# A change to a kernel

A Trainium2 kernel in Tile. Each change is traced through the code before it is run; then its result is given, and at the end why.

## The inputs

From the reference program:

~~~python
D_MODEL = 1024
BATCH = 1
SEQ = 2048
DEPTH = 2
DEC_BATCH = 8
DEC_SEQ = 4
PAST_LEN = 4096
PAGE_SIZE = 128
N_A_LAYERS = DEPTH // 2
N_B_LAYERS = DEPTH - N_A_LAYERS
EXPAND = 2
BRANCH_WIDTH = EXPAND * D_MODEL
A_HEADS = 4
A_KEY_WIDTH = D_MODEL // 2
A_HEAD_DK = A_KEY_WIDTH // A_HEADS
A_HEAD_DV = BRANCH_WIDTH // A_HEADS
A_GATE_RANK = 16
A_GATE_NORMALIZER = 16.0
A_CHUNK = 64
A_IN_WIDTH = 2 * A_KEY_WIDTH + 2 * BRANCH_WIDTH + A_GATE_RANK
B_HEAD_DIM = 64
B_HEADS = BRANCH_WIDTH // B_HEAD_DIM
B_KV_HEADS = 4
B_GROUP = B_HEADS // B_KV_HEADS
B_KV_WIDTH = B_KV_HEADS * B_HEAD_DIM
B_IN_WIDTH = 2 * BRANCH_WIDTH
WINDOW = 128
SWA_BLOCK = 128
ROPE_THETA = 10000.0
RMS_EPS = 1e-6
kernel_name = 'yoco_gla_swa_sink_decoder_step'
_drawn_inputs = setup_inputs
def setup_inputs(seed: int = 0) -> dict:
    key = jax.random.key(seed)
    ks = jax.random.split(key, 24)
    def nrm(k, shape, scale):
        return jax.random.normal(k, shape, jnp.float32) * scale
    win_buf = min(WINDOW, PAST_LEN)
    return {
        'x_prompt': nrm(ks[0], (BATCH, SEQ, D_MODEL), 1.0),
        'x_sample': nrm(ks[1], (DEC_BATCH, DEC_SEQ, D_MODEL), 1.0),
        'state_gla': nrm(ks[2], (N_A_LAYERS, DEC_BATCH, A_HEADS, A_HEAD_DK, A_HEAD_DV), 0.5),
        'cache_swa_k': nrm(ks[3], (DEC_BATCH, win_buf, B_KV_HEADS, B_HEAD_DIM), 1.0),
        'cache_swa_v': nrm(ks[4], (DEC_BATCH, win_buf, B_KV_HEADS, B_HEAD_DIM), 1.0),
        'a_norm': 1.0 + nrm(ks[5], (N_A_LAYERS, D_MODEL), 0.02),
        'a_w_in': nrm(ks[6], (N_A_LAYERS, D_MODEL, A_IN_WIDTH), D_MODEL ** -0.5),
        'a_w_gate2': nrm(ks[7], (N_A_LAYERS, A_GATE_RANK, A_KEY_WIDTH), A_GATE_RANK ** -0.5),
        'a_b_gate': nrm(ks[8], (N_A_LAYERS, A_KEY_WIDTH), 0.1),
        'a_out_norm': 1.0 + nrm(ks[9], (N_A_LAYERS, A_HEAD_DV), 0.02),
        'a_w_out': nrm(ks[10], (N_A_LAYERS, BRANCH_WIDTH, D_MODEL), BRANCH_WIDTH ** -0.5),
        'kv_norm': 1.0 + nrm(ks[11], (D_MODEL,), 0.02),
        'w_k': nrm(ks[12], (D_MODEL, B_KV_WIDTH), D_MODEL ** -0.5),
        'w_v': nrm(ks[13], (D_MODEL, B_KV_WIDTH), D_MODEL ** -0.5),
        'k_norm': 1.0 + nrm(ks[14], (B_HEAD_DIM,), 0.02),
        'b_norm': 1.0 + nrm(ks[15], (N_B_LAYERS, D_MODEL), 0.02),
        'b_w_in': nrm(ks[16], (N_B_LAYERS, D_MODEL, B_IN_WIDTH), D_MODEL ** -0.5),
        'b_q_norm': 1.0 + nrm(ks[17], (N_B_LAYERS, B_HEAD_DIM), 0.02),
        'b_sinks': nrm(ks[18], (N_B_LAYERS, B_HEADS), 0.5),
        'b_w_out': nrm(ks[19], (N_B_LAYERS, BRANCH_WIDTH, D_MODEL), BRANCH_WIDTH ** -0.5),
    }
def setup_inputs(seed=0):
    import zlib
    import numpy as np
    out = dict(_drawn_inputs(seed))
    spreads = {}
    factors = {'a_out_norm': 5.524,
     'kv_norm': 2.755,
     'k_norm': 2.936,
     'b_norm': 8.0,
     'b_q_norm': 8.0,
     'b_sinks': 58.857}
    for name, (base, spread) in spreads.items():
        noise = np.random.default_rng([zlib.crc32(name.encode()), seed]).standard_normal(out[name].shape)
        drawn = base * np.exp(spread * noise) if base else spread * noise
        out[name] = __import__('jax').numpy.asarray(drawn.astype(out[name].dtype))
    for name, factor in factors.items():
        out[name] = (out[name] * factor).astype(out[name].dtype)
    return out
~~~

## The kernel

This version passes the check below. Parts that the changes do not touch are left out, as marked.

~~~python
from contextlib import ExitStack
import numpy as np
import concourse.bass as bass
import concourse.tile as tile
from concourse import mybir
from concourse.masks import make_identity
F32 = mybir.dt.float32
F16 = mybir.dt.float16
BF16 = mybir.dt.bfloat16
U8 = mybir.dt.uint8
AF = mybir.ActivationFunctionType
ALU = mybir.AluOpType
AX = mybir.AxisListType
PSUM = bass.MemoryType.PSUM
DRAM = bass.MemoryType.DRAM
P = 128
D = 1024
SEQ = 2048
NCH = SEQ // P
NBL = 4
KT = D // P
AH, DK, DV = 4, 128, 512
RANK = 16
HD = 64
NKV = 4
GRP = 8
NS, TS = 8, 4
# ... lines 28 to 34 left out
SW = 1024.0
# ... lines 36 to 38 left out
SOG = 16.0
OSC = 1.0 / (SOG * SW)
# ... lines 41 to 43 left out
NW = 12
# ... lines 45 to 49 left out
PR = (1, 4, 2, 0)
class Ctx:
    pass
def build(tc, i, o):
    nc = tc.nc
    ctx = ExitStack()
    with ctx:
        cp = ctx.enter_context(tc.tile_pool(name="cp", bufs=1))
        sb = ctx.enter_context(tc.tile_pool(name="sb", bufs=2))
        ps = ctx.enter_context(tc.tile_pool(name="ps", bufs=1, space=PSUM))
        dr = ctx.enter_context(tc.tile_pool(name="dr", bufs=1, space=DRAM))
        _body(tc, nc, cp, sb, ps, dr, i, o)
def _body(tc, nc, cp, sb, ps, dr, i, o):
    uniq = [0]
    def nm(s):
        uniq[0] += 1
        return f"{s}_{uniq[0]}"
    def T(tag, shape, dt, bufs=None):
        return sb.tile(shape, dt, tag=tag, name=nm(tag), **({} if bufs is None else {"bufs": bufs}))
    def PT(tag, shape, dt=F32, bufs=1):
        return ps.tile(shape, dt, tag=tag, name=nm(tag), bufs=bufs)
# ... lines 71 to 73 left out
    def order(x):
        if pin[0] and pin[1] is not None:
# ... lines 76 to 82 left out
    def later(dst, src, q=nc.sync):
        tc.keep_in_program_order(q.dma_start(dst, src))
# ... lines 85 to 103 left out
    def gain(t, src, load):
        load(t, src.rearrange("(k p) -> p k", p=P))
        dve.tensor_scalar(t, t, SW, None, ALU.mult)
    gs_a, gs_kv, gs_b = (C(n, [P, KT], F32) for n in ("gsa", "gskv", "gsb"))
    gs_o = C("gso", [P, 4], F32)
    gain(gs_a, i["a_norm"][0], nc.scalar.dma_start)
    kvS = C("kvS", [SMP, 2, NKV, HD], F32)
    hsd = dr.tile([SMP, D], F32, tag="hsd", name="hsd")
# ... lines 112 to 117 stand in the diff
        done = 0
        for n, f in enumerate(main):
            f()
            upto = len(fill) * (n + 1) // len(main)
            for g in fill[done:upto]:
                g()
            done = upto
        for g in fill[done:]:
            g()
    def run(steps):
        for f in steps:
            f()
    def mix(a, b):
        out = []
        weave([lambda f=f: out.append(f) for f in a], [lambda f=f: out.append(f) for f in b])
        return out
    def behind(steps, n):
# ... lines 135 to 137 left out
        return [lambda f=f: one(f) for f in steps]
    def rsqrt(ss, n, a, b, k=1, r=None):
        m = T("rs_m", [P, 8], F32, 4)
        r = T("rs_r", [P, 8], F32, 6) if r is None else r
        pool.tensor_scalar(m[:n, :k], ss, a, b, ALU.mult, ALU.add)
        pool.tensor_tensor(r[:n, :k], m[:n, :k], mhalf[:n, :k], ALU.pow)
        return r
    def split(dst, src, sc=None, eng=dve):
        hi, lo = dst
        if sc is None:
# ... lines 148 to 152 left out
    class Unit:
# ... lines 154 to 156 left out
        def steps(self):
            if self.pre is not None:
                return [self.fetch]
            return [lambda half=half: self.load(half) for half in range(2)]
        def convert(self, half, dst):
# ... lines 162 to 164 left out
            for n, (off, w, src) in enumerate(self.parts):
                if self.groups:
                    g, z = self.groups, len(self.parts)
                    to = raw.rearrange("p (g z d) -> p z g d", z=z, g=g)[:, n]
                    nc.sync.dma_start(to, src[half * P : (half + 1) * P].rearrange("p (g d) -> p g d", g=g))
                    continue
                nc.sync.dma_start(
                    raw.rearrange("p (k c) -> p k c", c=ncol)[:, :, off : off + w],
                    src[half * nk * P : (half + 1) * nk * P].rearrange("(k p) c -> p k c", p=P),
                )
            if gs is None:
                split((dst(0), dst(1)), raw, SW)
                return
            for n in range(nk):
                d = slice(n * ncol, (n + 1) * ncol)
                k = self.kts[half * nk + n]
                split((dst(0)[:, d], dst(1)[:, d]), raw[:, d], gs[:, k : k + 1])
        def load(self, half):
            if self.t is None:
                self.t = T("W", [P, 2, 1024], F16, NW)
            self.convert(half, lambda hl: self.t[:, hl, half * 512 : half * 512 + 512])
        def prepare(self):
            uniq[0] += 1
            self.pre = dr.tile([P, 2, 1024], F16, tag=f"pre{uniq[0]}", name=f"pre{uniq[0]}")
            def one(half):
                t = T("pst", [P, 2, 512], F16, 2)
                self.convert(half, lambda hl: t[:, hl])
                nc.gpsimd.dma_start(self.pre[:, :, half * 512 : half * 512 + 512], t)
            return behind([lambda half=half: one(half) for half in range(2)], 200)
        def fetch(self):
            self.t = T("W", [P, 2, 1024], F16, NW)
            nc.sync.dma_start(self.t, self.pre)
        def __call__(self, k, hl, s):
            return self.t.rearrange("p z (k c) -> p z k c", c=self.ncol)[:, hl, k, s]
    ALL = slice(0, None)
    class Cols:
        def __init__(self, w, c0, ncol, gs, ng):
            self.per = 1024 // ncol
            self.units = []
            for u in range(w.shape[0] // P // self.per):
                k0 = u * self.per
                self.units.append(Unit([(0, ncol, w[k0 * P : (k0 + self.per) * P, c0 : c0 + ncol])], ncol, gs, [(k0 + n) % ng for n in range(self.per)]))
        def steps(self):
            return [f for u in self.units for f in u.steps()]
        def prepare(self):
            return [f for u in self.units for f in u.prepare()]
        def __call__(self, kt, hl, s=ALL):
            return self.units[kt // self.per](kt % self.per, hl, s)
        def cols(self, n):
            return [lambda kt, hl, x=x: self(kt, hl, slice(x * P, (x + 1) * P)) for x in range(n)]
    PASSES = ((0, 0), (0, 1), (1, 0))
    def proj_steps(out, lhs, rhs, nk, per=4):
        todo = [(k, n, a, b) for k in range(nk) for n, (a, b) in enumerate(PASSES)]
        box = []
        def step(part):
            if not box:
                box.append(out())
# ... lines 222 to 228 stand in the diff
        if both:
            junk = T("S", [P, 512], F32, 1)
            dve.tensor_tensor_reduce(junk, xh[1], xh[1], 1.0, 0.0, ALU.mult, ALU.add, ss[:, 1:2])
        else:
            act(junk[:n], xh[1], AF.Square, accum_out=ss[:n, 1:2])
        dve.tensor_tensor(ss[:n, 2:3], ss[:n, 0:1], ss[:n, 1:2], ALU.add)
        r = rsqrt(ss[:n, 2:3], n, 1.0 / D / SU / SU, EPS / SU / SU)
        xt = [T("ogT", [P, D], F16, 2) for _ in range(2)]
        for half in range(2):
            cs = slice(half * 512, half * 512 + 512)
            if both is None:
                pool.tensor_scalar(xh[half], xh[half], r[:n, 0:1], None, ALU.mult)
                split((xt[0][:n, cs], xt[1][:n, cs]), xh[half], eng=pool)
# ... lines 242 to 248 stand in the diff
    nc.scalar.dma_start(wg_raw, i["a_w_in"][0, :, 5120:5136].rearrange("(k p) c -> p k c", p=P))
    wg = T("ogTs", [P, KT, 6 * RANK], F16, 1)
    w2 = T("w2", [6 * RANK, 512], F16, 1)
    gl = T("gl", [6 * RANK, NBL, 512], F16, 1)
    gls = C("gls", [6 * RANK, SMP], F16)
    def split_wg():
        pool.tensor_tensor(wg_raw, wg_raw, gs_a.unsqueeze(2).to_broadcast([P, KT, RANK]), ALU.mult)
        pool.tensor_copy(wg[:, :, :RANK], wg_raw)
# ... lines 257 to 259 left out
    def load_w2():
# ... lines 261 to 264 left out
        lo = slice(2 * RANK, 4 * RANK)
        dve.scalar_tensor_tensor(w2[lo], raw[lo], SW, w2[lo], ALU.mult, ALU.subtract)
    def glow(u, n, dst):
        pg = PT("tr", [P, 512], bufs=2)
        for k in range(KT):
            for b in range(2):
                mm(pg[: 6 * RANK, :n], wg[:, k, :], u[:, k, b, :], start=k == 0 and b == 0, stop=k == KT - 1 and b == 1)
        act(dst, pg[: 6 * RANK, :n], AF.Copy, scale=DESC * SQ)
        lo = slice(4 * RANK, 6 * RANK)
        dve.scalar_tensor_tensor(dst[lo], pg[lo, :n], DESC * SQ, dst[lo], ALU.mult, ALU.subtract)
    def logs(g, h, n, mask, bt):
        pz = PT("tr", [P, 512], bufs=2)
        mm(pz[:, :n], w2[:, h * P : (h + 1) * P], g, start=True, stop=True)
        t = T("E", [P, 512], F32, 2)
# ... lines 279 to 282 left out
        z = T("E", [P, 512], F32, 2)
        dve.tensor_scalar(z[:, :n], pz[:, :n], bgate[:, AH + h : AH + h + 1], 0.0, ALU.add, ALU.min)
        dve.scalar_tensor_tensor(z[:, :n], z[:, :n], sc, t[:, :n], ALU.mult, ALU.subtract)
        dve.tensor_tensor_scan(bt[:, :n], mask, z[:, :n], 0.0, ALU.mult, ALU.add)
    def u_steps(j):
        def chunk(c):
            if j > 0:
                t = T("W", [P, D], F32, NW)
                xh = [t[:, :512], t[:, 512:]]
            else:
                xh = [T("v", [P, 512], F32, 4) if c > 1 else T(tag, [P, 512], F32, 2) for tag in ("st", "sth")]
            for half in range(2):
                nc.sync.dma_start(xh[half], i["x_prompt"][0, j * 512 + c * P : j * 512 + (c + 1) * P, half * 512 : half * 512 + 512])
            norm_T(xh, P, lambda hl: uT[j][:, :, hl, c * P : (c + 1) * P], j == 0)
        return behind([lambda c=c: chunk(c) for c in range(4)], 20 if j > 0 else 0)
    def glow_u(j):
        glow(uT[j], 512, gl[:, j])
    xs_in = i["x_sample"].flatten_outer_dims()
    def us_step():
        t = T("W", [SMP, D], F32, NW)
        nc.sync.dma_start(t, xs_in)
        xh = [t[:, :512], t[:, 512:]]
        norm_T(xh, SMP, lambda hl: uTs[:, :, hl, :])
# ... lines 306 to 308 left out
    def head_weights(h):
# ... lines 310 to 314 left out
        w.q = lambda kt, hl: w.qk[kt // 4](kt % 4, hl, slice(0, P))
        w.k = lambda kt, hl: w.qk[kt // 4](kt % 4, hl, slice(P, 2 * P))
        w.v = Cols(w_in, 1024 + h * DV, 512, gs_a, KT)
        w.g = Cols(w_in, 3072 + h * DV, 512, gs_a, KT)
        return w
    class Blk:
        def __init__(self, h, j, w):
            self.h, self.j, self.w = h, j, w
            self.v, self.sg = {}, {}
        def qk_steps(self):
            out = []
            for w, at in ((self.w.q, "q"), (self.w.k, "k")):
                st, box = proj_steps(lambda: PT("pj", [P, 512], bufs=2), w, lambda k, b: uT[self.j][:, k, b, :], KT)
                def fin(at=at, box=box):
                    t = T(at + "T", [P, 512], F32, 1)
                    act(t, box[0], AF.Copy, scale=DESC * SQ)
                    setattr(self, at, t)
                out += st + [fin]
            def lg():
                self.bt = T("bt", [P, 512], F32, 2)
                logs(gl[:, self.j], self.h, 512, rmask, self.bt)
# ... lines 336 to 338 left out
        def qk_first(self):
            pt = [PT("pj", [P, 512], bufs=2) for _ in range(2)]
            def chunk(c):
                s = slice(c * P, (c + 1) * P)
                for w, t in zip((self.w.q, self.w.k), pt):
                    for k in range(KT):
                        for n, (a, b) in enumerate(PASSES):
                            mm(t[:, s], w(k, a), uT[0][:, k, b, s], start=k == 0 and n == 0, stop=k == KT - 1 and n == 2)
            def fin():
                for at, t in zip("qk", pt):
                    x = T(at + "T", [P, 512], F32, 1)
                    act(x, t, AF.Copy, scale=DESC * SQ)
                    setattr(self, at, x)
                self.bt = T("bt", [P, 512], F32, 2)
                logs(gl[:, 0], self.h, 512, rmask, self.bt)
            return [lambda c=c: chunk(c) for c in range(4)], fin
        def vg_steps(self, c, which_=(0, 1)):
            out = []
            for which in which_:
                w = (self.w.v, self.w.g)[which]
                st, box = proj_steps(lambda: PT("pj", [P, 512], bufs=2), lambda k, a: uT[self.j][:, k, a, c * P : (c + 1) * P], w, KT)
                def fin(which=which, box=box):
                    if which == 0:
                        v = T("v", [P, 2, 512], F16, 4)
                        split((v[:, 0], v[:, 1]), box[0], DESC * SQ)
                        self.v[c] = v
                    else:
                        s = T("sg", [P, 512], F32, 4)
                        act(s, box[0], AF.Tanh, scale=0.5 * DESC)
                        dve.scalar_tensor_tensor(s, s, 1.0, box[0], ALU.add, ALU.mult)
                        self.sg[c] = s
                out += st + [fin]
            return out
        def level_steps(self):
            def diag():
                S = self.S = T("S", [P, 512], F32, 1)
                Sv = S.rearrange("p (c t) -> p c t", t=P)
                E = T("E", [P, 512], F32, 2)
                dve.tensor_tensor(E, self.q, self.k, ALU.mult)
                X = T("X", [P, 2, 512], F16, 2)
# ... lines 379 to 384 left out
            def level(li, m):
                bt, S, qT, kT = self.bt, self.S, self.q, self.k
# ... lines 387 to 389 left out
                E = T("E", [P, 512], F32, 2)
# ... lines 391 to 403 left out
                X = T("X", [P, 2, 512], F16, 2)
# ... lines 405 to 444 left out
        def chunk_steps(self, c):
            s = slice(c * P, (c + 1) * P)
            h, j = self.h, self.j
            first = j == 0 and c == 0
            last = j == NBL - 1 and c == 3
            box = {}
            def kv():
# ... lines 452 to 471 left out
            def upd():
                sn = box["sn"]
                if last:
                    fin = T("E", [P, 512], F32, 2)
# ... lines 476 to 491 left out
    def spill_og(og, dst, h, eng):
        ot = T("ogT", [P, 2, 512], F16, 2)
        split((ot[:, 0], ot[:, 1]), og, eng=eng)
        nc.sync.dma_start(dst[:, :, h * 512 : (h + 1) * 512], ot)
    def sproj_steps(tiles, nk, act_hi_lo):
        box = []
# ... lines 498 to 510 left out
        def total(dst, x0, x1, scale):
            for a in range(x0, x1, 1):
                if a == x0 or a % 8 == 0:
                    b = min(x1, a // 8 * 8 + 8)
                    src = box[a // 8][:, a % 8 : b - a // 8 * 8]
                    d = dst[:, a - x0 : b - x0]
                    act(d, src[:, :, 1], AF.Copy, scale=scale)
                    dve.scalar_tensor_tensor(d, src[:, :, 0], scale, d, ALU.mult, ALU.add)
        return [lambda x=x, w=w: one(x, w) for x, w in enumerate(tiles)], total
    def silu2(g):
        t = T("sq2", [P, 4, SMP], F32, 1)
        act(t, g, AF.Tanh, scale=0.5 * DESC)
        dve.scalar_tensor_tensor(g, t, 1.0, g, ALU.add, ALU.mult)
    ogTs = [None]
    class SampleA:
        def __init__(self, h, w):
            self.h, self.w = h, w
        def proj_steps(self):
            w = self.w
            st, total = sproj_steps([w.q, w.k] + w.v.cols(4) + w.g.cols(4), KT, lambda: uTs)
            def fin():
                self.qkv = T("sqk", [P, 6, SMP], F32, 1)
                total(self.qkv, 0, 6, DESC * SQ)
                self.sg = T("ssg", [P, 4, SMP], F32, 1)
                total(self.sg, 6, 10, 1.0)
                silu2(self.sg)
            if self.h == 0:
                st.append(lambda: glow(uTs, SMP, gls))
            return st + [fin]
        def steps(self):
# ... lines 541 to 548 left out
            def diag():
                if h == 0:
                    ogTs[0] = T("ogTs", [P, 16, 2, SMP], F16, 1)
                bx["bt"] = T("sbt", [P, SMP], F32, 1)
                logs(gls, h, SMP, rms, bx["bt"])
                qs, ks = self.qkv[:, 0, :], self.qkv[:, 1, :]
                S = bx["S"] = T("S", [96, SMP], F32, 1)
                X0 = dup3(T("ssm", [P, 2, 3, SMP], F16, 1), ks)
                X1 = dup3(T("sq2", [P, 2, 3, SMP], F16, 1), qs)
                pd = PT("lev", [P, 512])
                for n, (a, b) in enumerate(PASSES):
                    mm(pd[:96, :SMP], f(X0, a), X1[:, b, 0, :], start=n == 0, stop=n == 2)
                dve.tensor_tensor(S, pd[:96, :SMP], id3, ALU.mult)
            def level(li, m):
                bt, S = bx["bt"], bx["S"]
                qs, ks = self.qkv[:, 0, :], self.qkv[:, 1, :]
                vw = lambda t: vw_(t, m)
                btv = vw(bt)
                ref = btv[:, :, 0, m - 1 : m].to_broadcast([P, SMP // 2 // m, m])
                E = T("k1", [P, SMP], F32, 2)
                Ev = vw(E)
                dve.tensor_tensor(Ev[:, :, 0, :], ref, btv[:, :, 0, :], ALU.subtract)
                dve.tensor_tensor(Ev[:, :, 1, :], btv[:, :, 1, :], ref, ALU.subtract)
                act(E, E, AF.Exp, scale=1.0 / 16)
                dve.tensor_tensor(Ev[:, :, 0, :], Ev[:, :, 0, :], vw(ks)[:, :, 0, :], ALU.mult)
                dve.tensor_tensor(Ev[:, :, 1, :], Ev[:, :, 1, :], vw(qs)[:, :, 1, :], ALU.mult)
                X = dup3(T("ssm", [P, 2, 3, SMP], F16, 1), E)
                pl = PT("lev", [P, 512])
                pv = pl[:96, :16].rearrange("p (B m) -> p B m", m=m)
                for n, (a, b) in enumerate(PASSES):
                    mm(pv, f(X, a), vw(X[:, b, 0, :])[:, :, 1, :], start=n == 0, stop=n == 2)
                dve.copy_predicated(vw(S)[:, :, 1, :], lvs[:, li, :].rearrange("p (B m) -> p B m", m=m), pv)
            def mid():
                bt, S = bx["bt"], bx["S"]
# ... lines 583 to 587 left out
                act(E0, bt, AF.Exp, scale=1.0 / 16)
# ... lines 589 to 596 left out
            def stack():
                bt = bx["bt"]
# ... lines 599 to 601 left out
                dve.tensor_tensor(b3(E1), b3(bt)[:, :, TS - 1 : TS].to_broadcast([P, NS, TS]), b3(bt), ALU.subtract)
# ... lines 603 to 607 left out
                pk = PT("tr", [96, P], bufs=2)
                pv_ = PT("tr", [96, 512], bufs=2)
                z3 = lambda t: t.rearrange("p z t -> p (z t)")
                tp(pk, z3(E3), idf)
                for x in range(4):
                    tp(pv_[:, x * P : (x + 1) * P], z3(vd[:, x]), idf)
                kst = bx["kst"] = T("sV", [96, P], F16, 1)
                act(kst, pk, AF.Copy)
                dve.tensor_tensor(kst[32:64], pk[32:64], kst[32:64], ALU.subtract)
                vst = bx["vst"] = T("ke", [96, 512], F16, NG)
                act(vst, pv_, AF.Copy)
                dve.tensor_tensor(vst[64:96], pv_[64:96], vst[64:96], ALU.subtract)
# ... lines 620 to 629 stand in the diff
                    mm(bx["po"], bx["qm"][:, a, b, :], sh[:, z], start=False, stop=b == NS - 1 and n == 2)
                km = T("skn", [96, P], F16, 2)
                dve.tensor_scalar(km, bx["kst"], bm[:, b : b + 1], None, ALU.mult)
                pkv = PT("kv", [P, 512])
# ... lines 634 to 640 stand in the diff
                ob = T("pst", [SMP, 512], F32, 2)
                ss = T("ss", [P, 3], F32, 4)
                act(ob, po, AF.Square, accum_out=ss[:SMP, 0:1])
                k2 = (2.0 / (DESC * SOG)) ** 2
                r = rsqrt(ss[:SMP, 0:1], SMP, k2 / DV, k2 * EPS * OA * OA * DK)
                dve.tensor_scalar(ob, po, r[:SMP, 0:1], None, ALU.mult)
                pt = PT("tr", [P, 4, SMP], bufs=2)
                for x in range(4):
                    tp(pt[:, x, :], ob[:, x * P : (x + 1) * P], idf[:SMP, :SMP])
                sg = self.sg
                dve.tensor_tensor(sg, pt, sg, ALU.mult)
                split((ogTs[0][:, h * 4 : h * 4 + 4, 0, :], ogTs[0][:, h * 4 : h * 4 + 4, 1, :]), sg)
            return [diag, lambda: level(0, 2), lambda: level(1, 1), mid, stack] + [lambda b=b: seq(b) for b in range(NS)] + [fin]
    def out_w(w, half, gs):
        return Cols(w, half * 512, 512, gs, 4)
    class KV(Cols):
        def __init__(self):
            self.per = 2
            kv = NKV * HD
            rows = [slice(u * 2 * P, (u + 1) * 2 * P) for u in range(KT // 2)]
            self.units = [Unit([(0, kv, i["w_k"][x]), (kv, kv, i["w_v"][x])], 2 * kv, gs_kv, [2 * u, 2 * u + 1], NKV) for u, x in enumerate(rows)]
    kvw = KV()
    class GroupW:
        def __init__(self, g):
            self.kv = [kvw] if g == 0 else []
            self.q = Cols(i["b_w_in"][0], g * 512, 512, gs_b, KT)
            self.g = Cols(i["b_w_in"][0], BW + g * 512, 512, gs_b, KT)
        def steps(self):
            return [f for w in self.kv + [self.q, self.g] for f in w.steps()]
        def prepare(self):
            return [f for w in self.kv + [self.q, self.g] for f in w.prepare()]
    gw = [GroupW(g) for g in range(NKV)]
    wob = [out_w(i["b_w_out"][0], half, None) for half in range(2)]
    prep = [f for w in gw + wob for f in w.prepare()]
    def some(n=2):
        out = prep[:n]
        del prep[:n]
        return out
    def rope_table(n, w, hf):
        H2 = HD // 2
        N2 = NCH // 2
# ... lines 682 to 691 left out
    hw = {0: head_weights(0)}
    cur = Blk(0, 0, hw[0])
    qk_chunk, qk_fin = cur.qk_first()
    first = u_steps(0)
    qkw = [f for u in hw[0].qk for f in u.steps()]
    run([first[0]] + qkw[:2] + [first[1]] + qkw[2:] + first[2:4])
    split_wg()
    run(hw[0].v.steps())
    load_w2()
    bgate = C("bgate", [P, 2 * AH], F32)
    later(bgate[:, :AH], i["a_b_gate"][0].rearrange("(h p) -> p h", p=P))
    dve.tensor_scalar(bgate[:, AH:], bgate[:, :AH], SQ * SW, None, ALU.mult)
    run(qk_chunk + [lambda: glow_u(0), qk_fin])
    u1 = u_steps(1)
    run(u1)
    lvm = T("lvm", [P, 7, 256], U8, 1)
    f = T("pst", [P, 7, 64], F32, 2)
    later(f, i["c_lvl"])
# ... lines 710 to 716 stand in the diff
    samp = None
    sparts = []
    for n, (h, j) in enumerate(blocks):
        nxt = None
        if n + 1 < len(blocks):
            h2, j2 = blocks[n + 1]
            nxt = Blk(h2, j2, hw[h2])
        side = []
        if n == 0:
            side = u_steps(2)
        elif n == 1:
            side = u_steps(3) + [us_step]
        lv = nxt.level_steps() if nxt else []
        last = j == NBL - 1
        late = j == 0 and h > 0
        if n > 0:
            weave(cur.vg_steps(0, (0,) if late else (0, 1)), prev_tail)
        if last:
            samp = SampleA(h, cur.w)
            for f in samp.proj_steps():
                f()
        if nxt:
            for f in nxt.qk_steps():
                f()
        if late:
            weave(cur.vg_steps(0, (1,)), [])
# ... lines 743 to 757 stand in the diff
                    for u in hw[h + 1].qk:
                        for f in u.steps():
                            f()
            sparts = []
        if n == 0:
            gain(gs_o, i["a_out_norm"][0], later)
            gain(gs_kv, i["kv_norm"], later)
            gain(gs_b, i["b_norm"][0], later)
# ... lines 766 to 776 left out
            for x_, g in enumerate((i["b_q_norm"][0], i["k_norm"])):
# ... lines 778 to 806 left out
            psk = PT("tr", [P, NKV], bufs=2)
# ... lines 808 to 810 left out
        prev_tail = cur.chunk_steps(3) + (nxt.decay_steps() if nxt else [])
        if j == NBL - 1:
            sparts = samp.steps()
            prev_tail += sparts[:4]
            del sparts[:4]
            if nxt is None:
                prev_tail += sparts
        cur = nxt
# ... lines 819 to 839 stand in the diff
            t = T("ssg", [P, 4, SMP], F32, 1)
            total(t, 0, 4, OSC)
            pt = PT("tr", [SMP, 512], bufs=2)
            for x in range(4):
# ... lines 844 to 865 stand in the diff
        nc.sync.dma_start(xr, xs_in[:, cs])
        h = T("st", [SMP, 512], F32, 2)
        dve.tensor_tensor(h, pt, xr, ALU.add)
        nc.sync.dma_start(hsd[:, cs], h)
        if half == 1:
# ... lines 871 to 883 stand in the diff
        hs = [sh[0], sh[1], H2]
        eng.tensor_tensor(t1, src, ct.unsqueeze(1).to_broadcast(sh), ALU.mult)
        eng.tensor_tensor(t2[:, :, :H2], src[:, :, H2:], st[:, :H2].unsqueeze(1).to_broadcast(hs), ALU.mult)
        eng.tensor_tensor(t2[:, :, H2:], src[:, :, :H2], st[:, H2:].unsqueeze(1).to_broadcast(hs), ALU.mult)
    h3 = lambda t: t.rearrange("p (h d) -> p h d", d=HD)
    Vall = T("rmask", [P, NV, 2, HD], F16, 1)
    Vt = [Vall[:, n] for n in range(NV)]
    Kd = [dr.tile([P, NKV, 2, P], F16, tag=f"Kd{c}", name=f"Kd{c}") for c in range(NCH)]
    Vd = [dr.tile([P, NKV, 2, HD], F16, tag=f"Vd{c}", name=f"Vd{c}") for c in range(NCH)]
    skvd = dr.tile([P, NKV, SMP], F32, tag="skvd", name="skvd")
# ... lines 894 to 896 left out
    class BBlk:
# ... lines 898 to 900 left out
        def steps(self):
            g, c, w = self.g, self.c, self.w
            u = uT[c // 4]
            ts = slice((c % 4) * P, (c % 4 + 1) * P)
            lhs = lambda k, a: u[:, k, a, ts]
            qst, qb = proj_steps(lambda: PT("pj", [P, 512], bufs=2), lhs, w.q, KT, 2)
            if g == 0:
                kst, kb = proj_steps(lambda: PT("tr", [P, 512], bufs=2), lhs, kvw, KT, 2)
            else:
                kst, kb = [], []
            gst, gb = proj_steps(lambda: PT("tr" if g else "pj", [P, 512], bufs=2), lhs, w.g, KT, 2)
            def q_norm():
                ss = T("ss9", [P, 8], F32, 2)
                sq = T("E", [P, 512], F32, 2)
                act(sq, qb[0], AF.Square)
                dve.tensor_reduce(ss, h3(sq), AX.X, ALU.add)
# ... lines 917 to 922 left out
                pool.tensor_tensor(q1, q1, q2, ALU.add)
            def k_load():
                n = 4 if g == 0 else 2
                self.rt = T("bt", [P, 4, HD], F32, 2)
                nc.sync.dma_start(self.rt[:, :n], rtd[:, c, :n])
            def k_norm():
# ... lines 929 to 932 left out
                jk = T("E", [P, 512], F32, 2)
                act(f3(jk[:, : NKV * HD]), pk, AF.Square)
                dve.tensor_reduce(ssk[:, :NKV], f3(jk[:, : NKV * HD]), AX.X, ALU.add)
# ... lines 936 to 939 left out
                k3 = T("E", [P, 512], F32, 2)
# ... lines 941 to 944 left out
                pool.tensor_tensor(t1, t1, t2, ALU.add)
                if c == NCH - 1:
                    nc.sync.dma_start(o["ckp"][0], t1)
                    vf = T("E", [P, 512], F32, 2)[:, : NKV * HD]
# ... lines 949 to 953 left out
            def k_fetch():
                V = Vt[(g * NCH + c) % NV]
# ... lines 956 to 960 left out
            def gate():
                sg = self.sg = T("sg", [P, 512], F32, 4)
                act(sg, gb[0], AF.Tanh, scale=0.5 * DESC)
                dve.scalar_tensor_tensor(sg, sg, 1.0, gb[0], ALU.add, ALU.mult)
            def q_split():
# ... lines 966 to 968 left out
                Q = self.Q = T("X", [P, GRP, P], F16, 2)
                nc.sync.dma_start(Q, Qs.rearrange("p h a d -> p (h a d)"), transpose=True)
            def both(f, *gs):
# ... lines 972 to 976 left out
            if g == 0:
                head = [both(kst[0], k_load)] + kst[1:-1] + [both(kst[-1], k_norm)] + qst[:KL] + [both(qst[KL], k_fetch)] + qst[KL + 1 : -1]
            else:
                head = [both(qst[0], k_load)] + qst[1:KL] + [both(qst[KL], k_fetch)] + qst[KL + 1 : -1]
            return head + [both(qst[-1], q_norm)] + gst[:QL] + [both(gst[QL], q_split)] + gst[QL + 1 : -1] + [both(gst[-1], gate)]
        def attend_steps(self):
# ... lines 983 to 1036 left out
            def first():
# ... lines 1038 to 1045 left out
    class SampleB:
        def __init__(self, g, w):
            self.g, self.w = g, w
        def proj_steps(self):
            w = self.w
            first = [x for v in w.kv for x in v.cols(NKV)]
            st, total = sproj_steps(w.q.cols(4) + w.g.cols(4) + first, KT, lambda: uTs)
            def fin():
                if first:
                    t = T("sq1", [P, NKV, SMP], F32, 1)
                    total(t, 8, 12, 1.0)
                    nc.sync.dma_start(skvd, t)
                self.qk = T("sqk", [P, 5, SMP], F32, 1)
                nc.sync.dma_start(self.qk[:, 0, :], skvd[:, self.g])
                total(self.qk[:, 1:], 0, 4, 1.0)
                self.sg = T("ssg", [P, 4, SMP], F32, 1)
                total(self.sg, 4, 8, 1.0)
                silu2(self.sg)
            return st + [fin]
        def steps(self):
# ... lines 1066 to 1069 left out
            def norm():
# ... lines 1071 to 1078 left out
                kv = bx["kv"] = T("skv", [N, P], F32, 1)
# ... lines 1080 to 1082 left out
            def square():
                kv, qr = bx["kv"], bx["qr"]
# ... lines 1085 to 1093 left out
            def norm_k():
                kv, rk = bx["kv"], bx["rk"]
# ... lines 1096 to 1104 left out
                split((Vn[:N, 0], Vn[:N, 1]), kv[:, HD:], DESC * VB)
                KK = bx["KK"] = T("sKK", [N, 2, HD], F16, 1)
                split((KK[:, 0], KK[:, 1]), kr, eng=pool)
            def norm_q():
# ... lines 1109 to 1113 left out
                pool.tensor_tensor(q1, q1, q2, ALU.add)
# ... lines 1115 to 1121 left out
            def norm_2():
                Qh, KK = bx["Qh"], bx["KK"]
                pK = PT("tr", [P, N], F16, bufs=2)
# ... lines 1125 to 1127 left out
                pQ = PT("tr", [P, GRP, N], F16, bufs=2)
# ... lines 1129 to 1132 left out
            def norm_3():
                QL = bx["QLs"]
                pL = PT("tr", [HD, GRP, N], F16, bufs=2)
# ... lines 1136 to 1140 left out
            def cache():
                kc = T("st", [P, NS, HD], F32, 2)
                nc.sync.dma_start(kc, i["cache_swa_k"][:, :, g, :].rearrange("b j d -> j b d"))
                vc = T("st", [P, NS, HD], F32, 2)
# ... lines 1145 to 1150 left out
            def cache_2():
                KC = bx["KC"]
                pKc = PT("tr", [P, NS, P], F16, bufs=2)
# ... lines 1154 to 1157 left out
            def att(tq):
# ... lines 1159 to 1161 left out
                pS = PT("o", [P, 160], bufs=2)
# ... lines 1163 to 1167 left out
                bs = slice(tq * 4, tq * 4 + 4)
# ... lines 1169 to 1173 left out
                dve.tensor_tensor_reduce(sm, pS, smask[:, tq, :], 1.0, sk, ALU.add, ALU.max, mx[:, 0:1])
# ... lines 1175 to 1177 left out
                dve.tensor_tensor(mx[:, 2:3], mx[:, 2:3], mx[:, 3:4], ALU.add)
                dve.reciprocal(mx[:, 2:3], mx[:, 2:3])
                dve.tensor_scalar(sm, sm, mx[:, 2:3], None, ALU.mult)
            def att_2(tq):
                sm = bx["sm"]
                pP = PT("tr", [P, 2, P], bufs=2)
# ... lines 1184 to 1194 left out
            def att_3(tq):
                Pc, VC, Vn = bx["Pc"], bx["VC"], bx["Vn"]
                pO = PT("kv", [P, GRP // 2, 4, TS])
                for b4 in range(4):
                    b = tq * 4 + b4
                    for pr in range(2):
                        out = pO[pr * HD : (pr + 1) * HD, :, b4, :]
                        rr = lambda t: t.rearrange("p (x z) t -> p z x t", z=2)[:, pr]
                        for n, (a, z) in enumerate(PASSES):
                            mm(out, VC[:, b, z, :], rr(Pc[:, 0, a, b4]), start=n == 0, stop=False)
                        for n, (a, z) in enumerate(PASSES):
                            mm(out, Vn[:, z, :], rr(Pc[:, 1, a, b4]), start=False, stop=n == 2)
                of = T("skn2", [P, GRP // 2, 16], F32, 1)
                tk = slice(tq * 16, tq * 16 + 16)
# ... lines 1209 to 1220 stand in the diff
        cs = slice(half * 512, half * 512 + 512)
        hr = T("E", [P, 512], F32, 2)
        nc.sync.dma_start(hr, hd[c][:, cs])
        y = T("st", [P, 512], F32, 2)
        dve.scalar_tensor_tensor(y, pp, OSC, hr, ALU.mult, ALU.add)
        nc.sync.dma_start(o["y"][0, c * P : (c + 1) * P, cs], y)
    def b_finish_s(half, pt):
        cs = slice(half * 512, half * 512 + 512)
        hr = T("E", [SMP, 512], F32, 2)
        nc.sync.dma_start(hr, hsd[:, cs])
        y = T("st", [SMP, 512], F32, 2)
        dve.tensor_tensor(y, pt, hr, ALU.add)
        nc.sync.dma_start(o["ys"].flatten_outer_dims()[:, cs], y)
# ... lines 1234 to 1236 left out
    bout = [out_steps(wob[0], 0, ogd2, b_finish, c) for c in range(3)]
    for t in range(-3, NKV * NCH):
        fill = []
        n = t + 3
        if n < NKV * NCH:
            g, c = divmod(n, NCH)
            blk = BBlk(g, c, gw[g], blks[-1] if c else None)
            blks.append(blk)
            fill = blk.steps()
            parts[n] = blk.attend_steps()
            if c == (SMC if g + 1 < NKV else 0):
                sm = SampleB(g, gw[g])
                boundary += [lambda sm=sm: run(sm.proj_steps())] + sm.steps()
        elif n < NKV * NCH + 3:
            fill = bout[n - NKV * NCH][1:]
# ... lines 1252 to 1257 left out
        for x in ORDER:
            if x == "f":
                seen += 1
                upto = len(fill) * seen // nf
                run(fill[done:upto])
                done = upto
            elif lists[x]:
                lists[x].pop(0)()
        if n < NKV * NCH and c == 12:
            run(gw[g + 1].steps() if g + 1 < NKV else wob[0].steps())
        if n in (NKV * NCH - 5, NKV * NCH - 2, NKV * NCH):
            bout[(n - NKV * NCH + 6) // 3][0]()
        if boundary:
            boundary.pop(0)()
    for n, (od, ca) in enumerate((("cks", "cache_swa_k"), ("cvs", "cache_swa_v"))):
        later(o[od][:, : WIN - TS], i[ca][:, TS:])
    pin[0] = False
    run(out_steps(wob[0], 0, ogd2, b_finish, 3))
    for n, od in enumerate(("cks", "cvs")):
        for b in range(NS):
            nc.sync.dma_start(o[od][b, WIN - TS :], kvS[b * TS : (b + 1) * TS, n])
    wo, wo1 = wob
    for c in range(4, NCH):
        run(out_steps(wo, 0, ogd2, b_finish, c))
        if c == 10:
            run(wo1.steps())
    run(out_sample(wo, 0, b_finish_s))
    for c in range(NCH):
        run(out_steps(wo1, 1, ogd2, b_finish, c))
        if c == 8:
            run(out_sample(wo1, 1, b_finish_s))
def consts():
    lv = np.zeros((P, 7, 64), np.float32)
    s = np.arange(P)
    for n, m in enumerate(LEVELS):
        for t in range(64):
            lv[:, n, t] = (s // (2 * m) == t // m) & (s % (2 * m) < m)
    half = HD // 2
    inv = (np.float64(10000.0) ** (-(np.arange(half, dtype=np.float32) / np.float32(half)).astype(np.float64))).astype(np.float32)
# ... lines 1297 to 1300 left out
    rope = tables(np.arange(SEQ)).reshape(2, NCH, P, HD).transpose(0, 2, 1, 3)
# ... lines 1302 to 1309 left out
    for tq in range(2):
        b = tq * 4 + p // 32
        tt = p % TS
        old = np.arange(P)[None, :] >= tt[:, None]
        n = np.arange(SMP)[None, :]
        new = (n // TS == b[:, None]) & (n % TS <= tt[:, None])
# ... lines 1316 to 1361 left out
~~~

## The check

Each version is built for the chip and then run in the instruction-level simulator with its race detector on. The run must end, and the outputs must be finite and agree with the reference within bounds. A version can fail by a data race, a semaphore race, a deadlock, NaN or inf, wrong values, a read of memory that it has not written, or a refusal by the build. The simulator fills memory that was never written with NaN and refuses most reads of bytes that still belong to an earlier tile. Tile gives a tile its slot at its first write; tiles of one tag take their slots in the order in which the code first writes them, while other ready work may be reordered; a deadlock over slots is found when the kernel is built.

## Change 1, to the kernel above

~~~diff
--- before.py
+++ after.py
@@ -112,6 +112,7 @@
     rtd = dr.tile([P, NCH, 4, HD], F32, tag="rtd", name="rtd")
     ogd = [dr.tile([P, 2, BW], F16, tag=f"ogd{c}", name=f"ogd{c}") for c in range(NCH)]
     ogd2 = [dr.tile([P, 2, BW], F16, tag=f"oge{c}", name=f"oge{c}") for c in range(NCH)]
+    ud = [dr.tile([P, 2, D], F16, tag=f"ud{c}", name=f"ud{c}") for c in range(NCH - 4, NCH)]
     hd = [dr.tile([P, D], F32, tag=f"hd{c}", name=f"hd{c}") for c in range(NCH)]
     def weave(main, fill):
         main, fill = list(main), list(fill)
@@ -222,7 +223,7 @@
             for k, n, a, b in part:
                 mm(box[0], lhs(k, a), rhs(k, b), start=k == 0 and n == 0, stop=k == nk - 1 and n == 2)
         return [lambda part=todo[x : x + per]: step(part) for x in range(0, len(todo), per)], box
-    def norm_T(xh, n, dst, both=False):
+    def norm_T(xh, n, dst, both=False, flat=False):
         junk = T("og", [P, 512], BF16, 1)
         ss = T("ss", [P, 3], F32, 4)
         act(junk[:n], xh[0], AF.Square, accum_out=ss[:n, 0:1])
@@ -242,7 +243,10 @@
             else:
                 split((xt[0][:n, cs], xt[1][:n, cs]), xh[half], r[:n, 0:1])
         for hl in range(2):
-            nc.sync.dma_start(dst(hl), xt[hl][:n], transpose=True)
+            if flat:
+                nc.sync.dma_start(dst(hl), xt[hl][:n])
+            else:
+                nc.sync.dma_start(dst(hl), xt[hl][:n], transpose=True)
     uT = [T("uT", [P, KT, 2, 512], F16, 4) for _ in range(NBL)]
     uTs = C("uTs", [P, KT, 2, SMP], F16)
     wg_raw = T("E", [P, KT, RANK], F32, 2)
@@ -620,10 +624,14 @@
                 bx["po"] = PT("o", [SMP, 512], bufs=2)
                 mm(bx["po"], bx["Sh"], vst, start=True, stop=False)
             def seq(b):
-                if b % 2 == 0:
-                    bx["sr"] = T("W", [P, 2, 512], F32, NW)
-                    nc.sync.dma_start(bx["sr"], i["state_gla"][0, b : b + 2, h].rearrange("b p v -> p b v"))
-                sr = bx["sr"][:, b % 2]
+                if h == AH - 1:
+                    sr = T("bt", [P, 512], F32, 2)
+                    nc.sync.dma_start(sr, i["state_gla"][0, b, h])
+                else:
+                    if b % 2 == 0:
+                        bx["sr"] = T("W", [P, 2, 512], F32, NW)
+                        nc.sync.dma_start(bx["sr"], i["state_gla"][0, b : b + 2, h].rearrange("b p v -> p b v"))
+                    sr = bx["sr"][:, b % 2]
                 sh = T("pst", [P, 2, 512], F16, 2)
                 split((sh[:, 0], sh[:, 1]), sr, SST)
                 for n, (a, z) in enumerate(PASSES):
@@ -634,7 +642,9 @@
                 mm(pkv, km, bx["vst"], start=True, stop=True)
                 act(sr, sr, AF.Copy, scale=bx["ebl"][:, b : b + 1])
                 dve.scalar_tensor_tensor(sr, pkv, 1.0 / (SQ * SQ), sr, ALU.mult, ALU.add)
-                if b % 2:
+                if h == AH - 1:
+                    nc.sync.dma_start(o["st_s"][0, b, h], sr)
+                elif b % 2:
                     nc.sync.dma_start(o["st_s"][0, b - 1 : b + 1, h].rearrange("b p v -> p b v"), bx["sr"])
             def fin():
                 po = bx["po"]
@@ -710,7 +720,13 @@
     for li in range(7):
         pool.tensor_copy(lvm[:, li].rearrange("p (c t) -> p c t", t=64), f[:, li].unsqueeze(1).to_broadcast([P, 4, 64]))
     run(hw[0].g.steps())
-    wo = out_w(i["a_w_out"][0], 0, gs_o)
+    wo, wo1 = (out_w(i["a_w_out"][0], half, gs_o) for half in range(2))
+    box_o = {}
+    def wo_aside():
+        box_o["first"] = T("uT", [P, 4, 8, P], F16, 4)
+        t = T("uT", [P, 4, 2, 1024], F16, 4)
+        for u in range(4):
+            wo1.units[u].t = t[:, u]
     blocks = [(h, j) for h in range(AH) for j in range(NBL)]
     weave([f for c in range(4) for f in cur.vg_steps(c, (0,))] + cur.vg_steps(0, (1,)), cur.level_steps() + cur.decay_steps())
     prev_tail = []
@@ -743,15 +759,19 @@
         if last:
             ch = [cur.chunk_steps(c) for c in range(3)]
             weave([f for c in range(1, 4) for f in cur.vg_steps(c, (0,))], ch[0] + lv[:3] + ch[1][:3] + lv[3:5] + ch[2][:3])
-            run(hw[h + 1].v.steps() if h + 1 < AH else wo.steps()[:8])
+            run(hw[h + 1].v.steps() if h + 1 < AH else wo.steps()[4:])
             for c in range(1, 4):
                 weave(cur.vg_steps(c, (1,)), (ch[c - 1][3:] if c > 1 else []) + lv[3 + c * 2 : 5 + c * 2])
             for f in ch[2][3:]:
                 f()
-            run(hw[h + 1].g.steps() if h + 1 < AH else wo.steps()[8:])
+            run(hw[h + 1].g.steps() if h + 1 < AH else wo1.steps()[8:])
         else:
             for c in range(3):
                 more = side[c * 2 : c * 2 + 2] if n < 2 else some(PR[j])
+                if n == len(blocks) - 2:
+                    if c == 0:
+                        wo_aside()
+                    more = (wo1.steps()[:8] + wo.steps()[:4])[c * 4 : c * 4 + 4]
                 weave(cur.vg_steps(c + 1, (0, 1) if n else (1,)), mix(cur.chunk_steps(c) + lv[(0,3,6)[c]:(3,6,8)[c]], sparts[(0,3,7)[c]:(3,7,99)[c]]) + more)
                 if j == NBL - 2 and h + 1 < AH and c == 0:
                     hw[h + 1] = head_weights(h + 1)
@@ -819,21 +839,41 @@
     def out_steps(wo, half, ogs, finish, c):
         ot = []
         def load():
-            if ogs is ogd2:
-                t = T("uT", [P, 4, 8, P], F16, 4)
-            elif half == 0 and c == 0:
-                tt = [T("W", [P, 2, 8, P], F16, NW) for _ in range(2)]
-                t = None
+            t = T("uT", [P, 4, 8, P], F16, 4)
             for q in range(4):
-                if ogs is ogd2:
-                    ot.append(t[:, q])
-                elif half == 0 and c == 0:
-                    ot.append(tt[q // 2][:, q % 2])
-                else:
-                    ot.append(T(("sg", "v")[c % 2], [P, 8, P], F16, 4))
+                ot.append(t[:, q])
                 nc.sync.dma_start(ot[q], ogs[c][:, q % 2, q // 2 * D : q // 2 * D + D], transpose=True)
         st, box = proj_steps(lambda: PT("pj", [P, 512], bufs=2), lambda k, a: ot[k // 8 * 2 + a][:, k % 8, :], wo, 16)
         return [load] + st + [lambda: finish(half, c, box[0])]
+    def a_out(c):
+        ot, hs = [], []
+        def load():
+            for q in range(4):
+                ot.append(box_o["first"][:, q] if c == 0 else T(("sg", "v")[c % 2], [P, 8, P], F16, 4))
+                nc.sync.dma_start(ot[q], ogd[c][:, q % 2, q // 2 * D : q // 2 * D + D], transpose=True)
+        def fin(half, pp):
+            cs = slice(half * 512, half * 512 + 512)
+            xr = T("X", [P, 512], F32, 2)
+            nc.sync.dma_start(xr, i["x_prompt"][0, c * P : (c + 1) * P, cs])
+            h = T(("E", "st")[half], [P, 512], F32, 2)
+            dve.scalar_tensor_tensor(h, pp, OSC, xr, ALU.mult, ALU.add)
+            nc.sync.dma_start(hd[c][:, cs], h)
+            hs.append(h)
+            if half == 0:
+                return
+            cc = c % 4
+            if c >= NCH - 4:
+                norm_T(hs, P, lambda hl: ud[cc][:, hl], flat=True)
+                return
+            if cc == 0:
+                uT[c // 4] = T("uT", [P, KT, 2, 512], F16, 4)
+            u = uT[c // 4]
+            norm_T(hs, P, lambda hl: u[:, :, hl, cc * P : (cc + 1) * P])
+        out = []
+        for half, w in enumerate((wo, wo1)):
+            st, box = proj_steps(lambda: PT("pj", [P, 512], bufs=2), lambda k, a: ot[k // 8 * 2 + a][:, k % 8, :], w, 16)
+            out.append(st + [lambda half=half, box=box: fin(half, box[0])])
+        return load, out
     def out_sample(wo, half, finish_s):
         st, total = sproj_steps(wo.cols(4), 16, lambda: ogTs[0])
         def fin():
@@ -844,22 +884,6 @@
                 tp(pt[:, x * P : (x + 1) * P], t[:, x, :], idf)
             finish_s(half, pt)
         return st + [fin]
-    def a_finish(half, c, pp):
-        cs = slice(half * 512, half * 512 + 512)
-        rows = slice(c * P, (c + 1) * P)
-        xr = T("X", [P, 512], F32, 2)
-        nc.sync.dma_start(xr, i["x_prompt"][0, rows, cs])
-        h = T("st", [P, 512], F32, 2)
-        dve.scalar_tensor_tensor(h, pp, OSC, xr, ALU.mult, ALU.add)
-        nc.sync.dma_start(hd[c][:, cs], h)
-        if half == 1:
-            h0 = T("E", [P, 512], F32, 2)
-            nc.sync.dma_start(h0, hd[c][:, :512])
-            cc = c % 4
-            if cc == 0:
-                uT[c // 4] = T("uT", [P, KT, 2, 512], F16, 4)
-            u = uT[c // 4]
-            norm_T((h0, h), P, lambda hl: u[:, :, hl, cc * P : (cc + 1) * P])
     def a_finish_s(half, pt):
         cs = slice(half * 512, half * 512 + 512)
         xr = T("X", [SMP, 512], F32, 2)
@@ -871,13 +895,20 @@
             h0 = T("E", [SMP, 512], F32, 2)
             nc.sync.dma_start(h0, hsd[:, :512])
             norm_T((h0, h), SMP, lambda hl: uTs[:, :, hl, :])
-    weave(prev_tail, [f for c in range(7) for f in out_steps(wo, 0, ogd, a_finish, c)])
-    wo1 = out_w(i["a_w_out"][0], 1, gs_o)
-    for c in range(7, NCH):
-        weave(out_steps(wo, 0, ogd, a_finish, c), some() if c > 3 else [])
-        if c == 12:
-            run(out_sample(wo, 0, a_finish_s))
-            run(wo1.steps())
+    aout = [a_out(c) for c in range(NCH)]
+    tail = NCH - 2
+    lead = 4
+    aout[0][0]()
+    todo = []
+    for c in range(lead):
+        todo += [aout[c + 1][0]] + aout[c][1][0] + aout[c][1][1]
+    weave(prev_tail, todo)
+    for c in range(lead, tail):
+        aout[c + 1][0]()
+        weave(aout[c][1][0] + aout[c][1][1], some(5))
+        if c == 7:
+            for half, w in enumerate((wo, wo1)):
+                run(out_sample(w, half, a_finish_s))
     def rope_mul(eng, t1, t2, src, ct, st):
         H2 = HD // 2
         sh = list(src.shape)
@@ -1209,12 +1240,15 @@
                 dve.scalar_tensor_tensor(of, pO.rearrange("p x b t -> p x (b t)"), 2.0**-20, self.sg[:, :, tk], ALU.mult, ALU.mult)
                 split((smo[0][:, g * 4 : g * 4 + 4, 0, tk], smo[0][:, g * 4 : g * 4 + 4, 1, tk]), of)
             return [norm, square, norm_k, norm_q, split_q, norm_2, norm_3, cache, cache_2] + [lambda tq=tq, f=f: f(tq) for tq in range(2) for f in (att, att_2, att_3)]
-    for c in range(NCH):
-        weave(out_steps(wo1, 1, ogd, a_finish, c), some())
-        if c == 8:
-            run(gw[0].steps())
-        if c == 10:
-            run(out_sample(wo1, 1, a_finish_s))
+    aout[NCH - 1][0]()
+    weave(aout[tail][1][0] + aout[tail + 1][1][0], some(99))
+    run(gw[0].kv[0].steps() + gw[0].q.steps())
+    weave(aout[tail][1][1] + aout[tail + 1][1][1], [])
+    run(gw[0].g.steps())
+    uT[NBL - 1] = T("uT", [P, KT, 2, 512], F16, 4)
+    for c in range(4):
+        for hl in range(2):
+            nc.sync.dma_start(uT[NBL - 1][:, :, hl, c * P : (c + 1) * P], ud[c][:, hl], transpose=True)
     pin[0] = True
     ORDER = "AffffffffBfAfffffffAfffAfBffff"
     def b_finish(half, c, pp):
~~~

### Trace

1. Hunks in order.
   - `ud`: four DRAM tiles [P,2,D] F16.
   - `norm_T` gains `flat`, which stores `xt` untransposed.
   - `SampleA.seq`: head 3 takes its state from tag "bt" (2 slots), one b at a time, instead of "W" pairs.
   - `wo1` is built early; `wo_aside` makes two "uT" tiles, `first` and the store for `wo1` units 0 to 3.
   - Blocks 14 and 15 load parts of `wo` and `wo1`.
   - `out_steps` keeps only the "uT" form; `a_out` replaces `a_finish` and does both halves per chunk, holding `hs[0]` in "E".
   - Driver loops: `lead = 4`, `tail = 14`, samples at c == 7, the last pair split by half, then `uT[3]` is rebuilt from `ud`.

2. `ud`: who writes before the read? `fin(1)` for c = 12..15 has `cc = c % 4` = 0..3 and calls `norm_T(..., ud[cc][:, hl], flat=True)`. Both hl planes, [128,1024] each, are written from `xt[hl][:n]` with n = P. The readers `ud[c][:, hl]`, c = 0..3, come after `aout[15][1][1]`. Shapes agree: [128,1024] transposes into `uT[3][:, :, hl, c*P:(c+1)*P]`, which is [128,8,128]. The transpose is issued from sync, writes SBUF and has a 2-byte dtype; the Trainium skill's DMA page (DMA Transpose) asks for exactly that, with a partition dim that is a multiple of 16. Tile's tracked dependencies order the DRAM write before the read and serialize the transposing streams.

3. Does `norm_T` alter `hs`, which also goes to `hd`? `both` defaults to False, so the `both is None` branch that scales in place is not taken; `split` reads `xh[half]` with scale r. The DMA to `hd` and the norm both only read.

4. `seq` for h = 3. Each b = 0..7 loads `state_gla[0,b,3]` ([128,512]) into a "bt" tile of 2 KiB, scales it in place, adds `pkv` and stores to `st_s[0,b,3]`. Trips 0, 4 and 7 touch only their own b. "bt" has two slots: block 15's `bt` is created before, and its readers precede the sample's seq steps in `prev_tail`; block 14's is finished. At worst seq(b) waits for seq(b-2)'s store. For h < 3 the pair store stays under `elif b % 2`.

5. "uT" slots. The originals `uT[0..3]` fill four. Block 14 is (h=3, j=2); `uT[0]` and `uT[1]` had their last readers in blocks 12 and 13, since `nxt` at n = 14 uses `uT[3]`. `first` is created first but written later, at `aout[0][0]()`; a slot goes at first write, so `t` takes one free slot and `first` the other. `t` is 4*2*1024*2 = 16384 bytes, equal to 8*2*512*2. New `uT[0]` (c=0) and `uT[1]` (c=4) take the slots of old `uT[2]` and `uT[3]`. `uT[2]` (c=8) needs the slot of `first`, last read by `aout[0]`. New `uT[3]` needs the slot of `t`, last read by `wo1` in `aout[15]` half 1, which stands before it. Slots come from a free pool, so the long life of `t` blocks nobody.

6. `wo1` units. `units[u].t = t[:, u]` is [P,2,1024], so `load` skips its allocation and writes `[:, hl, half*512:...]`. `wo1.steps()[:8]` is units 0 to 3, both halves; n = 14 takes indices 0..3, 4..7, 8..11, the last being `wo.steps()[:4]`, units 0 and 1. Recreating the lists per c makes no tiles. `gs_o` is filled at n == 0. Remaining loads: `wo.steps()[4:]` is units 2 to 7, `wo1.steps()[8:]` units 4 to 7. Every unit is written exactly once.

7. "W" count, NW = 12. Head 3 holds 2 (qk) + 4 (v) + 4 (g) = 10; plus two `wo` units, 12. At n = 15, `samp.proj_steps` and the v projections precede `wo.steps()[4:]`, so 6 are released and 6 taken: 12. After the g projections, 4 out and 4 in: 12. The head-3 sample takes none, which step 4 arranges. Later `wo` is last read in half 0 of `aout[15]`; then kv (4) and q (4) take its 8. `wo1`'s four go to `gw[0].g` after half 1. Exact at every trip.

8. Are all `prep` steps done before `gw[0]` fetches? The printed list has 8 + 4*16 + 32 = 104 entries. Blocks take 6 (n=2), 21, 21 and 15 (n=12,13) = 63; 41 remain, and ten trips of `some(5)` cover 50. `some(99)` is empty and harmless.

9. Operand tiles "sg" and "v", four slots each. Load 1 writes four "v" while `v[3]` of block 15 may have readers later in `prev_tail`. Those readers need no "v" allocation, and the fill they compete with is `aout[0]`, which reads `first`, not "v". The DMA waits while other ready work goes on. Load 2 on "sg" waits for `sg[3]` alike. From there load c+1 comes after `aout[c-1]`, its tag's previous user; load 15 follows `aout[13]`. No cycle.

10. "E" has 2 slots, and `hs[0]` now stays live from `fin(0)` to `fin(1)`. Could `logs` in the sample's `diag`, needing `t` and `z` together, lock against it? `z` would wait for `fin(1)`, which takes "X", "st", "og", "ss", "rs_m", "rs_r", "ogT" and "uT" but no "E". `diag` and `level` take "sbt", "S", "ssm", "sq2", "k1", "lev", "tr". Sample `fin` takes "ss", but stands 13 steps after `diag`, while `fin(0)` to `fin(1)` spans 13 of 108 fill steps over some 19 main steps, so it is not between. The chunk's and `mid`'s left-out lines could matter here; nothing printed shows a cycle.

11. "E" at the end: `aout[14]` and `aout[15]` each keep one `hs[0]`, both slots. Between them and the half-1 steps run only `fetch` calls, which use "W". Half 1 takes "st". Each `norm_T` releases its own "E".

12. Samples at c == 7: `ogTs` is complete after `prev_tail`; `wo` and `wo1` are fully loaded; half 0 writes `hsd` before half 1 reads it. `a_finish_s` takes one "E" when no `hs` is open. The weight names: `aout` is built before `wo, wo1 = wob` rebinds them, and `proj_steps` receives `w` by value.

13. Sources for the loads: `ogd[0..3]` were spilled for head 3 in block 12; `ogd[15]` is written in `prev_tail`, which ends before load 15. "pj" is taken and released one half at a time, so accumulation groups do not overlap beyond two tiles.

14. The riskiest new access is the long-held `hs[0]` in "E" woven with `prev_tail`; it closes because `T(("E", "st")[half], ...)` gives half 1 the "st" tag, so its release asks for no "E". The slot counts for "W" and "uT" come out exactly full, never over. What remains is the unseen tag use in the chunk steps. The forecast is that the version passes.

Verdict before the run: it passes the check (chance of passing: 80 in 100).

### Result

The version produced NaN or inf.

~~~text
NonfiniteError: pre37_187 has 131072 nan elements, 50%
~~~

## Trying a fix

A `pre` tile is [P, 2, 1024], 262144 elements; 131072 NaN is one unwritten half. Each unit puts two `one(half)` steps in `prep`, and `some()` deletes what it returns. At n = 14, j = 2, `more = ... some(PR[j])` still runs for each c and removes 2 steps, then the change's `more = (wo1.steps()[:8] + wo.steps()[:4])[...]` overwrites them unrun: six steps lost. The printed calls took 63 before (6 + 21 + 21 + 15), so the loss starts at a second half and leaves that unit half-written. That this is `pre37_187` is likely; the printed lines do not settle its index. Later `some(5)` calls cannot recover deleted entries. The repair must choose the block-14 loads before `some` is called; running both lists would add pressure there needlessly.

~~~diff
--- before.py
+++ after.py
@@ -768,9 +768,10 @@
         else:
             for c in range(3):
-                more = side[c * 2 : c * 2 + 2] if n < 2 else some(PR[j])
                 if n == len(blocks) - 2:
                     if c == 0:
                         wo_aside()
                     more = (wo1.steps()[:8] + wo.steps()[:4])[c * 4 : c * 4 + 4]
+                else:
+                    more = side[c * 2 : c * 2 + 2] if n < 2 else some(PR[j])
                 weave(cur.vg_steps(c + 1, (0, 1) if n else (1,)), mix(cur.chunk_steps(c) + lv[(0,3,6)[c]:(3,6,8)[c]], sparts[(0,3,7)[c]:(3,7,99)[c]]) + more)
                 if j == NBL - 2 and h + 1 < AH and c == 0:
~~~

Block 14 now leaves `prep` alone. The 41 steps of the printed list left after block 13 fit the 50 places of the ten `some(5)` trips, and `some(99)` takes any rest before the first fetch, so both halves of every `pre` tile are written. Nothing new is allocated; the six steps only run later. What remains is a fault that the NaN hid, and the unsettled index of the named tile. Chance of passing: 85 in 100.

The patched version passed the check.

The run confirms the cure: with block 14 leaving `prep` alone, no NaN is left and no second fault showed; it was not run on a chip. The patch gives up nothing of the change and adds no order; the six steps run in later trips. It does not confirm the tie to `pre37_187`, which the try called likely: the printed lines put the half-written tile at `pre40` or later. No other printed place drops steps.

## Why change 1 failed

The code decides the case: a step popped from a work list has to be run, because `some` returns `prep[:n]` and also runs `del prep[:n]`. Before the change the value of `more` always went into `weave`, so every popped step ran.

The name in the message places the hole at least three units earlier than the printed list does, since at least eight names are drawn before the first `prepare`. The printed lines do not say why.

A chip would be harmed too, since nothing writes those DRAM weights and the projections that use them (of `gw[3]`, by the printed list) would multiply whatever bytes lie there (not run).

The trace in hindsight. Step 8 went wrong. It asked the right question, then wrote "Blocks take 6 (n=2), 21, 21 and 15 (n=12,13) = 63; 41 remain". It left out block 14, where the unchanged line above the new `if` still calls `some(PR[j])`. The count should have been 69 removed, 63 run and 35 left of the 104 printed entries. Its remark that `some(99)` is "empty and harmless" hid the loss: an empty list shows that every step was removed, not that every step ran.

Step 6 traced the three n = 14 slices of `more` and did not look at the value they overwrite. Step 1 passed over it as well. `PR = (1, 4, 2, 0)`, the body of `some` and the order of the two assignments were all printed, and they give two lost steps on each of three trips before any run.

To carry over. When a change reassigns a variable after an existing line has filled it, check whether that earlier expression has a side effect such as popping from a work list. Count the steps that run, not only those that leave the list.
